# A change to a kernel

A Trainium2 kernel in Tile. Each change is traced through the code before it is run; then its result is given, and at the end why.

## The inputs

From the reference program:

~~~python
D_MODEL = 1024
BATCH = 1
SEQ = 1024
DEPTH = 1
D_MIX = D_MODEL
ATT_HEADS = 8
HEAD_DIM = 64
D_ATT = ATT_HEADS * HEAD_DIM
D_CONV = D_MIX - D_ATT
DILATED_PATTERNS = ((128, 1), (512, 4), (2048, 16))
ROPE_THETA = 500000.0
ROT_DIM = HEAD_DIM // 4
CONV_WIDTH = 31
N_MEM = 256
XATT_HEADS = 4
XATT_HEAD_DIM = D_MODEL // XATT_HEADS
D_FF = 4 * D_MODEL
D_IN = 3 * D_ATT + 2 * D_CONV
EPS = 1e-6
NEG_INF = -1e30
GRID_W = 64
N_ATT_HEADS = 8
ATT_HEAD_DIM = 64
D_ATT_2 = N_ATT_HEADS * ATT_HEAD_DIM
WIN_H_MAX = 8
WIN_W = 16
Q_BLOCK_W = 16
KV_BLOCK_W = Q_BLOCK_W + WIN_W
N_COL_BLOCKS = GRID_W // Q_BLOCK_W
D_REC = D_MODEL
N_REC_BLOCKS = 16
REC_BLOCK = D_REC // N_REC_BLOCKS
CONV_W = 4
LRU_C = 8.0
N_DIR = 2
D_FF_2 = 4 * D_MODEL
D_IN_2 = 3 * D_ATT_2 + 2 * D_REC + 2 * D_MODEL
SPLITS = [int(v) for v in np.cumsum([D_ATT_2, D_ATT_2, D_ATT_2, D_REC, D_REC, D_MODEL])]
_drawn_inputs = setup_inputs
def setup_inputs(seed=0):
    out = dict(first_inputs(seed))
    for name, value in second_inputs(seed + 1).items():
        if name != "x":
            out[name + "_2"] = value
    return out
def setup_inputs(seed=0):
    import zlib
    import numpy as np
    out = dict(_drawn_inputs(seed))
    spreads = {}
    factors = {'norm_mix_g': 4.801,
     'conv_ln_g': 3.589,
     'conv_ln_b': 3.203,
     'norm_x_g': 8.0,
     'norm_mem_g': 8.0,
     'norm_mlp_g': 7.876,
     'rpb_2': 56.895,
     'b_rg_a_2': 28.092,
     'b_rg_i_2': 8.0}
    for name, (base, spread) in spreads.items():
        noise = np.random.default_rng([zlib.crc32(name.encode()), seed]).standard_normal(out[name].shape)
        drawn = base * np.exp(spread * noise) if base else spread * noise
        out[name] = __import__('jax').numpy.asarray(drawn.astype(out[name].dtype))
    for name, factor in factors.items():
        out[name] = (out[name] * factor).astype(out[name].dtype)
    return out
~~~

## The kernel

This version passes the check below. Parts that the changes do not touch are left out, as marked.

~~~python
import math
from collections import deque
from contextlib import ExitStack
import concourse.bass as bass
import concourse.tile as tile
from concourse import mybir
from concourse.masks import make_identity
F32 = mybir.dt.float32
F32R = mybir.dt.float32r
I32 = mybir.dt.int32
BF16 = mybir.dt.bfloat16
AF = mybir.ActivationFunctionType
ALU = mybir.AluOpType
AX = mybir.AxisListType.X
PSUM = bass.MemoryType.PSUM
DRAM = bass.MemoryType.DRAM
P = 128
S = 1024
D = 1024
KT = D // P
NT = S // P
EPS = 1e-6
NEG = -1e30
NW = 12
def fp(ap):
    return ap.bitcast(F32)
class Builder:
    def __init__(self, tc, ctx, ins, out):
        self.tc, self.nc, self.i, self.out = tc, tc.nc, ins, out
        pool = lambda name, **kw: ctx.enter_context(tc.tile_pool(name=name, **kw))
        self.cpool = pool("const", bufs=1)
        self.sm = pool("sm", bufs=8)
        self.slots = pool("slots", bufs=1)
# ... lines 34 to 36 left out
        self.ps2 = pool("ps2", bufs=2, space=PSUM)
# ... lines 38 to 42 left out
        self.banks = 2
        self.added = {}
        self.bg = deque()
    def nm(self, s="t"):
        self.n += 1
        return f"{s}{self.n}"
    def layout(self, ff):
        self.stage.close()
        pool = lambda name, bufs: self.stage.enter_context(self.tc.tile_pool(name=name, bufs=bufs, reuse_waits="tile"))
        self.ff = ff
        if ff == "down":
            self.kpool = [pool("ffd0", 1)]
            self.keeps = [self.kpool[0].tile([P, 2, 512], F32, tag=f"k{q}", name=self.nm("keep")) for q in range(2)]
# ... lines 56 to 59 left out
            self.keeps += [self.kpool[1].tile([P, 2, 512], F32, tag=f"k{q}", name=self.nm("keep")) for q in range(2, 9)]
# ... lines 61 to 70 left out
    def pr(self, name="pr"):
        return (self.prpool if self.ff else self.wk).tile([P, 384], F32, tag="pr", name=self.nm(name), bufs=3)
    def slot(self, i, shape=(P, 1024), dt=F32, name="sl"):
        return self.slots.tile(list(shape), dt, tag=f"s{i}", name=self.nm(name))
    def mm(self):
        self.nmm += 1
        tag = ("mm", "pv", "sc")[self.nmm % self.banks] if self.wide else "mm"
        return self.ps2.tile([P, 512], F32, tag=tag, name=self.nm("mm"))
    def pv(self):
        return self.ps2.tile([P, 512], F32, tag="pv", name=self.nm("pv"))
    def sc(self):
        return self.ps2.tile([P, 512], F32, tag="sc", name=self.nm("sc"))
    def tp(self):
        return self.ps2.tile([P, 512], F32, tag="tp", name=self.nm("tp"))
    def t2k(self, shape=(P, 512), dt=F32):
        return self.wk.tile(list(shape), dt, tag="t2k", name=self.nm("t2k"), bufs=12 if self.ff else 4)
    def ev(self, shape=(P, 512), dt=F32):
        return self.wk.tile(list(shape), dt, tag="ev", name=self.nm("ev"), bufs=2)
    def small(self, n=1, tag="s1", bufs=None):
        return self.sm.tile([P, n], F32, tag=f"{tag}_{n}", name=self.nm("sm"), bufs=bufs or (4 if n < 8 else 2))
    def pump(self, us, after=None):
        with ExitStack() if after is None else self.tc.issue_after(after.ins):
            while self.bg and us > 0:
                cost, fn = self.bg.popleft()
                fn()
                us -= cost
    def drain(self):
        self.pump(1e9)
    def split(self, hi, lo, src, scale=None, eng=None):
        nc = self.nc
        if scale is None:
            nc.scalar.activation(hi, src, AF.Copy)
            (eng or nc.vector).tensor_tensor(out=lo, in0=src, in1=fp(hi), op=ALU.subtract)
        else:
            nc.scalar.activation(hi, src, AF.Copy, scale=scale)
            nc.vector.scalar_tensor_tensor(
                out=lo, in0=src, scalar=scale, in1=fp(hi), op0=ALU.mult, op1=ALU.subtract
            )
    def wtile(self, shape, dt=F32R, name="w"):
        return self.wpool.tile(list(shape), dt, tag="w", name=self.nm(name))
    def w_s(self, *parts):
        tiles = []
        for hf in range(2):
            raw = self.rpool.tile([P, 4, 256], F32, tag="raw", name=self.nm("raw"))
# ... lines 115 to 125 left out
        def get(k, c0, c1):
            hi, lo = tiles[k // 4]
            return hi[:, k % 4, c0:c1], lo[:, k % 4, c0:c1]
        return get
    def w_t(self, w):
        raw = self.rpool.tile([P, 1024], F32, tag="raw", name=self.nm("raw"))
        self.wq.dma_start(out=raw, in_=w)
        hi, lo = self.wtile([P, 1024]), self.wtile([P, 1024])
        self.split(hi, lo, raw)
        return hi, lo
    def mm3(self, ps, pairs):
        nc = self.nc
        n = len(pairs)
        for i, ((sh, sl), (mh, ml)) in enumerate(pairs):
            nc.tensor.matmul(ps, sh, mh, start=(i == 0), stop=False)
            nc.tensor.matmul(ps, sh, ml, start=False, stop=False)
            self.last = nc.tensor.matmul(ps, sl, mh, start=False, stop=(i == n - 1))
    def halves(self, *slots, nk=KT, name="x"):
        n = nk // 2
        res = []
        for s in slots:
            hi = [self.slot(s[q], (P, 2, 512), F32R, name + "h") for q in range(n)]
            lo = [self.slot(s[n + q], (P, 2, 512), F32R, name + "l") for q in range(n)]
            res.append([(hi[k // 2][:, k % 2, :], lo[k // 2][:, k % 2, :]) for k in range(nk)])
        return res
    def gemm_s(self, w, c0, xT, evac, js=(0, 1)):
# ... lines 152 to 165 left out
        with self.tc.high_priority(offset=400):
            for j in js:
                evac(j, pj[j])
    def tok(self, xT, t):
        o = (t % 4) * P
        return [tuple(a[:, o : o + P] for a in x) for x in xT[t // 4]]
    def down(self, h, ts, chunk, ws, tok0=0, scale=None):
        part = lambda c, t: c[:, t * P - tok0 : t * P - tok0 + P] if not isinstance(c, list) else c[t // 4][:, t % 4 * P : t % 4 * P + P]
        for t in ts:
# ... lines 175 to 190 left out
    def transposes(self, dst, srcs):
        for i, s in enumerate(srcs):
            self.nc.tensor.transpose(dst[:, i * P : (i + 1) * P], s, self.ident)
    def rsqrt(self, v, n=1):
        nc = self.nc
        r, t, hv = (self.small(8, f"rs{i}", bufs=4)[:, :n] for i in range(3))
        ts = lambda o, a, s1, s2, p0, p1: nc.vector.tensor_scalar(out=o, in0=a, scalar1=s1, scalar2=s2, op0=p0, op1=p1)
        tt = lambda o, a, q: nc.vector.tensor_tensor(out=o, in0=a, in1=q, op=ALU.mult)
        ts(t.bitcast(I32), v.bitcast(I32), 1, None, ALU.logical_shift_right, ALU.bypass)
        ts(r.bitcast(I32), t.bitcast(I32), -1.0, float(0x5F3759DF), ALU.mult, ALU.add)
        ts(hv, v, -0.5, None, ALU.mult, ALU.bypass)
        for _ in range(3):
            if n == 1:
                nc.vector.scalar_tensor_tensor(out=t, in0=hv, scalar=r, in1=r, op0=ALU.mult, op1=ALU.mult)
            else:
                tt(t, r, hv)
                tt(t, t, r)
            nc.vector.scalar_tensor_tensor(out=r, in0=t, scalar=1.5, in1=r, op0=ALU.add, op1=ALU.mult)
        return r
    def mean_sq(self, out, src, junks=None):
        nc = self.nc
        for t, x in enumerate(src):
            junk = junks[t] if junks else self.t2k((P, 1024), BF16)
            nc.scalar.activation(junk, x, AF.Square, accum_out=out[:, t : t + 1])
        nc.vector.tensor_scalar(out=out, in0=out, scalar1=1.0 / D, scalar2=EPS, op0=ALU.mult, op1=ALU.add)
    def rms(self, src, junks=None):
        ms = self.small(8, "ms", bufs=4)[:, : len(src)]
        self.mean_sq(ms, src, junks)
        return self.rsqrt(ms, len(src))
    def to_T(self, srcs, g0, g, xT, ahead=400):
        o = (g0 % 4) * P
        with self.tc.high_priority(offset=ahead):
            for k in range(KT):
                ps = self.sc() if k % 2 else self.tp()
                self.transposes(ps, [y[:, k * P : (k + 1) * P] for y in srcs])
                hi, lo = xT[g0 // 4][k]
                self.split(hi[:, o : o + 256], lo[:, o : o + 256], ps[:, :256], scale=g[:, k : k + 1])
    def norm_T(self, src, g, xT, n):
        nc = self.nc
        for t0 in range(0, len(src), n):
            xs = src[t0 : t0 + n]
            r = self.rms(xs)
            for t, x in enumerate(xs):
                nc.vector.tensor_scalar(out=x, in0=x, scalar1=r[:, t : t + 1], scalar2=None, op0=ALU.mult)
            for g0 in range(0, len(xs), 2):
                self.to_T(xs[g0 : g0 + 2], t0 + g0, g, xT)
    def raw_T(self, h, g, xT):
        for g0 in range(0, 4, 2):
            self.to_T(h[g0 : g0 + 2], g0, g, xT)
        def rest():
            for g0 in range(4, NT, 2):
                self.to_T(h[g0 : g0 + 2], g0, g, xT, 100)
        self.bg.append((0, rest))
        ms = self.small(NT, "rms8")
        self.mean_sq(ms, h)
        return ms
    def columns(self, name, rows, eng):
        nc = self.nc
        n = sum(r.shape[0] for r in rows)
        raw = self.pr("raw")[:, :P]
# ... lines 251 to 254 left out
        ps = self.tp()
        nc.tensor.transpose(ps[:, :n], raw[:n, :], self.ident[:n, :n])
        t = self.cpool.tile([P, n], F32, name=name)
# ... lines 258 to 263 left out
    def consts(self):
# ... lines 265 to 277 left out
        self.conv_w = c.tile([P, 124], F32, name="conv_wh")
        nc.vector.tensor_scalar(out=self.conv_w, in0=cw, scalar1=0.5, scalar2=None, op0=ALU.mult)
        self.clg_h = c.tile([P, 4], F32, name="clg_h")
        nc.vector.tensor_scalar(out=self.clg_h, in0=self.cln_g, scalar1=0.5, scalar2=None, op0=ALU.mult)
        self.clb_h = c.tile([P, 4], F32, name="clb_h")
        nc.vector.tensor_scalar(out=self.clb_h, in0=self.cln_b, scalar1=0.5, scalar2=None, op0=ALU.mult)
        self.rope = c.tile([P, 2, 8, 8], F32, name="rope")
        nc.gpsimd.dma_start(out=self.rope, in_=i["c_rope"])
def mem_norm(b):
    nc = b.nc
    raw = []
    for t in range(2):
        r = b.slot(29 + t, name="mem")
        nc.sync.dma_start(out=r, in_=b.i["mem"][0, t * P : (t + 1) * P, :])
        raw.append(r)
    tl = [b.slot(20 + n, (P, 4, 256), F32R, "memT") for n in range(4)]
    memT = [(tl[k // 4][:, k % 4, :], tl[2 + k // 4][:, k % 4, :]) for k in range(KT)]
    b.norm_T(raw, b.g_mem, [memT], 2)
    return memT
# ... lines 297 to 313 left out
def mix_part(b):
    nc, i = b.nc, b.i
    w_in = i["w_in"][0]
    b.xk_d = b.dram.tile([4, P, 2, 2, 256], F32, name="xk_d")
    b.xv_d = b.dram.tile([4, P, 2, 2, 256], F32, name="xv_d")
    b.wlo = nc.gpsimd
    xc = i["x"][0].rearrange("(l c) d -> c l d", c=4)
    raw = [b.slot(16 + t, name="x") for t in range(NT)]
# ... lines 322 to 329 left out
    xT = b.halves(range(0, 8), range(8, 16))
# ... lines 331 to 335 left out
        def first():
            acc[m] = b.slot(16 + m, name="acc")
            nc.scalar.activation(acc[m], u[m], AF.Identity, scale=w(15), bias=b.conv_b[:, m : m + 1])
        def tap(k):
            d = k - 15
            lo, hi = max(0, -d), S - max(0, d)
            nc.vector.scalar_tensor_tensor(
                out=acc[m][:, lo:hi], in0=u[m][:, lo + d : hi + d], scalar=w(k), in1=acc[m][:, lo:hi],
                op0=ALU.mult, op1=ALU.add,
            )
# ... lines 346 to 358 left out
                def ev_g(j, ps, m=m):
                    nc.scalar.activation(th[m][:, j * 512 : j * 512 + 512], ps, AF.Tanh, scale=0.5)
                def ev_a(j, ps, m=m):
                    o = u[m].rearrange("p (l c) -> p c l", c=4)[:, 2 * j : 2 * j + 2, :]
                    v3 = lambda a: a.rearrange("p (c l) -> p c l", c=2)
                    nc.vector.scalar_tensor_tensor(
                        out=o, in0=v3(th[m][:, j * 512 : j * 512 + 512]), scalar=1.0, in1=v3(ps),
                        op0=ALU.add, op1=ALU.mult,
                    )
# ... lines 368 to 375 left out
    b.v_d = b.dram.tile([S, 512], F32, name="v_d")
# ... lines 377 to 385 left out
    b.qk_d = b.dram.tile([4, 4, P, S], F32, name="qk_d")
# ... lines 387 to 409 left out
            def stage(p=p, half=half, y=y):
                sl = slice(half * 512, half * 512 + 512)
                for isk in range(2):
                    ps = b.tp()
                    b.transposes(ps, [y[:, t4, isk * P : isk * P + P] for t4 in range(4)])
                    hi, lo = b.t2k(dt=F32R), b.t2k(dt=F32R)
                    b.split(hi, lo, ps, scale=None if isk else 0.125)
                    for s, a in enumerate((hi, lo)):
                        nc.sync.dma_start(out=b.qk_d[p, 2 * isk + s, :, sl], in_=fp(a))
# ... lines 419 to 453 left out
    b.at_d = b.dram.tile([2, 2, 2, P, 2, 512], F32, name="at_d")
    last = []
    def result(p, j, put):
        if p < 3:
            hl = [b.t2k(dt=F32R) for _ in range(2)]
            put(*hl)
            for s in range(2):
                nc.sync.dma_start(out=b.at_d[s, j, p // 2, :, p % 2, :], in_=fp(hl[s]))
            return
        if not last:
            last.extend(b.slot(26 + s, (P, 2, 512), F32R, "att") for s in range(2))
        put(*(a[:, j, :] for a in last))
# ... lines 466 to 493 left out
def dilated_pair(b, p, masks, result):
# ... lines 495 to 498 left out
    def load_head(hh):
        f0, g0 = hh * 64, 64 - hh * 64
        qc[hh] = b.slot((13, 5)[hh], dt=F32R, name="qc")
        kz[hh] = b.wtile([P, 1024]) if hh else b.slot(4, dt=F32R, name="kz")
        kx[hh] = b.slot(6 + hh, dt=F32R, name="kx")
        for dst, own, other in ((qc[hh], 0, 1), (kz[hh], 2, 3), (kx[hh], 3, 2)):
            ld(dst[f0 : f0 + 64, :], own, f0, 64)
            ld(dst[g0 : g0 + 64, :], other, f0, 64)
# ... lines 507 to 516 left out
    O = [b.slot(26 + 2 * (p % 2) + kind, (P, 8, 2, 64), name="o") for kind in range(2)]
# ... lines 518 to 550 left out
        def values(pt, kb):
            if kb == 0 and t % 4 == 0:
                pvs[0] = b.pv().rearrange("p (u n) -> p u n", u=4)
            pv = pvs[0]
            nc.tensor.matmul(pv[:, t % 4, 0:96], pt[:, kb, :], vs[kb][:, vo : vo + 96], start=(kb == 0), stop=(kb == 1))
            if kb == 1 and t % 4 == 3:
                nc.scalar.copy(out=O[kind][:, t - 3 : t + 1, hh, :], in_=pv[:, :, f0 - vo : f0 - vo + 64])
        return scores, values
    attend(b, [unit(hh, kind, t) for hh in range(2) for kind in (1, 0) for t in range(8)], 2, lambda: b.pump(1.2))
    tt = lambda o, a, c, op: nc.vector.tensor_tensor(out=o, in0=a, in1=c, op=op)
    sB, e, wt, wc = (b.small(32, n, bufs=1) for n in ("sB", "un", "wt", "wc"))
    M = b.small(16, "unM", bufs=1)
# ... lines 563 to 586 left out
    for j in range(2):
        at = b.t2k()
        ps = b.tp()
# ... lines 590 to 593 left out
        ps = b.tp()
# ... lines 595 to 597 left out
        result(p, j, lambda hi, lo: b.split(v3(hi), v3(lo), at.rearrange("p (c l) -> p l c", c=4)))
def softmax_probs(b, sc, msk, nm, den, n):
    pr = b.pr("pr")[:, :n]
    b.nc.vector.tensor_tensor_reduce(
        out=sc, in0=sc, in1=msk, scale=-1.0, scalar=3e38, op0=ALU.add, op1=ALU.min, accum_out=nm
    )
    b.nc.scalar.activation(pr, sc, AF.Exp, scale=-1.0, bias=nm, accum_out=den)
    return pr
def transposed(b, pr, nb, on_act):
    tp = b.tp()
    for q in range(nb):
        b.nc.tensor.transpose(tp[:, q * P : q * P + P], pr[:, q * P : q * P + P], b.ident)
        yield
    pt = b.wk.tile([P, 3, P], F32, tag="pt", name=b.nm("pt"), bufs=3)[:, :nb, :]
    src = tp[:, : nb * P].rearrange("p (q n) -> p q n", q=nb)
    if on_act:
        b.nc.scalar.copy(out=pt, in_=src)
    else:
        b.nc.vector.tensor_copy(out=pt, in_=src)
    yield pt
# ... lines 618 to 635 left out
    b.banks = 2
    xT = b.halves(range(0, 8), range(8, 16))
    rr = b.rsqrt(b.raw_T(h, b.g_x, xT), NT)
    lru_consts(b)
    pend = None
# ... lines 641 to 648 left out
        def proj(j):
            xq[j] = tuple(b.slot(24 + (j * 2 + s), (P, 2, 512), F32R, "xq") for s in range(2))
            for m in range(2):
                b.gemm_s(
                    w, m * P, xT, lambda j_, ps: b.split(xq[j_][0][:, m, :], xq[j_][1][:, m, :], ps, scale=0.0625), js=(j,)
                )
                b.drain()
# ... lines 656 to 678 left out
        def values(pT):
            oh, ol = (b.slot(28 + s, (P, 2, 512), F32R, "xo") for s in range(2))
            for m in range(2):
                ps = b.mm()
                b.mm3(ps, [((xv[:, kb, 0, m * P : m * P + P], xv[:, kb, 1, m * P : m * P + P]), pT[kb]) for kb in range(2)])
                b.split(oh[:, m, :], ol[:, m, :], ps)
            return [(oh[:, m, :], ol[:, m, :]) for m in range(2)]
# ... lines 686 to 694 left out
        pend = (values(p1), wo)
    b.down(h, range(4, 8), *pend, tok0=512)
def ff_part(b, h, g, w_up, w_down, side=()):
    b.layout("up")
    hid = b.dram.tile([32, P, S], F32, name=b.nm("hid_d"))
    h_d = b.dram.tile([S, D], F32, name=b.nm("h_d"))
    ff_up(b, h, g, w_up, hid, h_d, side)
    b.layout("down")
    return ff_down(b, h_d, hid, w_down)
def ff_up(b, h, g, w_up, hid, h_d, side):
    nc = b.nc
    side = deque(side)
    tt = lambda o, x, y, op: nc.vector.tensor_tensor(out=o, in0=x, in1=y, op=op)
    def weights(c):
        raw = [b.rpool.tile([P, 4, 256], F32, tag="raw", name=b.nm("wr")) for _ in range(2)]
        for k in range(2):
            b.wq.dma_start(
                out=raw[k],
                in_=w_up[k * 512 : (k + 1) * 512, c * 256 : (c + 1) * 256].rearrange("(k p) n -> p k n", p=P),
            )
        blk = lambda f, k: raw[k][:, :, f * P : (f + 1) * P]
        L = {}
        def part(i, src):
            t = (b.wpool2 if i in (1, 2, 5) else b.wpool).tile([P, 2, 4, P], F32R, tag="w", name=b.nm("w"))
            b.split(t[:, 0], t[:, 1], src)
            L[i] = t[:, 0], t[:, 1]
        s1 = b.t2k((P, 4, P)) if c else b.slot(30, (P, 4, P), name="s")
        part(1, blk(0, 0))
        part(2, blk(0, 1))
        tt(s1, blk(1, 0), blk(1, 1), ALU.add)
        part(5, s1)
        tt(blk(1, 0), blk(0, 0), blk(1, 0), ALU.subtract)
        tt(s1, s1, blk(0, 0), ALU.subtract)
        part(6, s1)
        tt(blk(0, 1), blk(0, 1), s1, ALU.subtract)
        part(3, blk(0, 1))
        part(7, blk(1, 0))
        part(4, blk(1, 1))
        return L
    W = {0: weights(0)}
    r2at = (28, 29, 30, 20)
    tags = {1: range(0, 4), 2: range(4, 8), 3: range(8, 12), 5: range(12, 16), 6: range(24, 28), 7: range(16, 20), 4: r2at}
    X = {i: [None] * 4 for i in tags}
    def xpart(i, k, src):
        t = b.slot(tags[i][k], (P, 2, 512), F32R, "x")
        b.split(t[:, 0], t[:, 1], src)
        X[i][k] = t[:, 0], t[:, 1]
    def normed(t0):
        out = []
        for t in range(t0, t0 + 4):
            if t % 2 == 0:
                ys = [b.slot(12 + t + q, name="xn") for q in range(2)]
                r = b.rms(h[t : t + 2], ys)
            y = ys[t % 2]
            nc.vector.tensor_scalar(out=y, in0=h[t], scalar1=r[:, t % 2 : t % 2 + 1], scalar2=None, op0=ALU.mult)
            nc.gpsimd.dma_start(out=h_d[t * P : (t + 1) * P, :], in_=h[t])
            out.append(y)
        return out
    def turned(xn, k, at):
        r = b.slot(at, (P, 2, 512), name="r")
        for n in range(2):
            ps = (b.tp, b.sc)[n]()
            kk = k + 4 * n
            b.transposes(ps, [y[:, kk * P : (kk + 1) * P] for y in xn])
            nc.scalar.activation(r[:, n], ps, AF.Copy, scale=g[:, kk : kk + 1])
        return r[:, 0], r[:, 1]
    r1 = []
    with b.tc.high_priority(offset=400):
        xn = normed(0)
        for k in range(4):
            r1.append(turned(xn, k, 8 + k))
            xpart(1, k, r1[k][0])
            xpart(2, k, r1[k][1])
    def second():
        with b.tc.high_priority(offset=400):
            xn = normed(4)
            pairs = [b.slot(21 + q, (P, 2, 512), name="t") for q in range(2)]
            ts = [pairs[k // 2][:, k % 2] for k in range(4)]
            r2 = []
            for k in range(4):
                r2.append(turned(xn, k, r2at[k]))
                tt(ts[k], r2[k][0], r1[k][0], ALU.subtract)
                xpart(5, k, ts[k])
            for k in range(4):
                tt(ts[k], r2[k][1], ts[k], ALU.subtract)
                xpart(6, k, ts[k])
            for k in range(4):
                tt(ts[k], r1[k][1], ts[k], ALU.subtract)
            for k in range(4):
                xpart(3, k, r2[k][1])
            for k in range(4):
                tt(r2[k][0], r2[k][1], r2[k][0], ALU.subtract)
                xpart(7, k, r2[k][0])
            for k in range(4):
                xpart(4, k, ts[k])
    banks, sums = {}, {}
    def product(c, i):
        bank = {1: "a", 2: "a", 5: "b", 3: "b", 6: "c", 7: "c", 4: "c"}[i]
        opens = i in (1, 5, 6)
        if opens:
            banks[c, bank] = b.ps2.tile([P, 512], F32, tag={"a": "mm", "b": "pv", "c": "sc"}[bank], name=b.nm("ff"))
        ps = banks[c, bank]
        wh, wl = W[c][i]
        for k in range(4):
            xh, xl = X[i][k]
            for q, (l, r) in enumerate(((wh, xh), (wh, xl), (wl, xh))):
                b.last = nc.tensor.matmul(
                    ps, l[:, k, :], r, start=(opens and k == 0 and q == 0), stop=(k == 3 and q == 2), skip_group_check=True
                )
        with b.tc.high_priority(offset=400):
            if i == 1:
                sums[c, 1] = b.t2k()
                nc.scalar.copy(out=sums[c, 1], in_=ps)
                return
            if i in (5, 6):
                sums[c, i] = b.t2k()
                tt(sums[c, i], ps, sums[c, 1], ALU.add)
                return
            o = b.t2k()
            if i == 2:
                nc.scalar.activation(o, ps, AF.Relu)
                tt(o, o, o, ALU.mult)
            else:
                tt(o, ps, sums[c, {3: 6, 7: 5, 4: 1}[i]], ALU.add)
                nc.vector.scalar_tensor_tensor(out=o, in0=o, scalar=0.0, in1=o, op0=ALU.max, op1=ALU.mult)
            f, j = {2: (0, 0), 3: (0, 1), 7: (1, 1), 4: (1, 0)}[i]
            nc.gpsimd.dma_start(out=hid[2 * c + f, :, j * 512 : (j + 1) * 512], in_=o)
    W[1] = weights(1)
    second()
    order = [(c, i) for i in (1, 2, 5, 6, 3, 7) for c in (0, 1)] + [(0, 4)]
    for c in range(2, 15):
        order += [(c, 1), (c - 1, 4)] + [(c, i) for i in (5, 6, 2, 3, 7)]
    order += [(15, 1), (14, 4), (15, 2)] + [(15, i) for i in (5, 6, 3, 7, 4)]
    work = None
    for c, i in order:
        if i == 1 and 1 <= c < 15:
            W[c + 1] = W.get(c + 1) or weights(c + 1)
            work = side.popleft() if side else None
            if work:
                work[0]()
        product(c, i)
        if i == 6 and work:
            work[1]()
            work = None
def ff_down(b, h_d, hid, w_down):
    nc = b.nc
    C = 16
    tt = lambda o, x, y, op: nc.vector.tensor_tensor(out=o, in0=x, in1=y, op=op)
    lsrc = lambda i, k, c: hid[2 * c + k, :, i * 512 : (i + 1) * 512]
    rsrc = lambda k, n, c: w_down[(2 * c + k) * P : (2 * c + k + 1) * P, n * 512 : (n + 1) * 512]
    def kept(tile):
        ts = [tile(q) for q in range(C // 2)]
        return [ts[c // 2][:, c % 2, :] for c in range(C)]
    slot = lambda i: b.slot(i, (P, 2, 512), name="keep")
    A = kept(slot)
    B = kept(lambda q: slot(8 + q))
    Z = kept(lambda q: slot(24 + q) if q < 7 else b.keeps[8])
    Y = kept(lambda q: b.keeps[q])
    h = [b.slot(16 + t, name="h") for t in range(NT)]
    flow = {}
    state = {"dma": None}
    def dma(dst, src):
        with ExitStack() if state["dma"] is None else b.tc.issue_after(state["dma"].ins):
            state["dma"] = nc.sync.dma_start(out=dst, in_=src)
    def stream(key, src):
        flow[key] = b.xpool.tile([P, 512], F32, tag="x", name=b.nm("x"))
        dma(flow[key], src)
    def residual(c):
        if c % 2 == 0:
            t = c // 2
            dma(h[t], h_d[t * P : (t + 1) * P, :])
    sub, add = ALU.subtract, ALU.add
    prods = [
        dict(s1=[(0, lambda c: lsrc(0, 0, c))], keep=[(A, lambda c: rsrc(0, 0, c))], left=0, right=A,
             to=((0, 0), (0, 1), (1, 0), (1, 1))),
        dict(keep=[(B, lambda c: lsrc(1, 0, c)), (Z, lambda c: lsrc(1, 1, c)), (Y, lambda c: rsrc(0, 1, c))],
             sums=[(Z, B, Z, add), (A, Y, A, sub)], left=Z, right=A, to=((0, 1), (1, 1))),
        dict(s0=[(1, lambda c: lsrc(0, 0, c)), (2, lambda c: rsrc(1, 1, c))],
             sums=[(B, 1, B, sub), (Y, 2, Y, sub)], left=B, right=Y, to=((1, 0), (1, 1))),
        dict(s0=[(3, lambda c: lsrc(0, 0, c))], keep=[(B, lambda c: rsrc(1, 1, c))],
             sums=[(Z, Z, 3, sub), (A, B, A, sub)], left=Z, right=A, to=((0, 1), (1, 0), (1, 1))),
        dict(keep=[(Y, lambda c: lsrc(0, 1, c))], sums=[(Z, Y, Z, sub)], left=Z, right=B, to=((0, 1),)),
        dict(keep=[(Z, lambda c: rsrc(1, 0, c))], left=Y, right=Z, to=((0, 0),)),
        dict(s1=[(4, lambda c: lsrc(1, 1, c))], sums=[(A, Z, A, sub)], left=4, right=A, to=((1, 0),)),
    ]
    steps = [(p, c) for p in prods for c in range(C)]
    at = lambda x, c: x[c] if isinstance(x, list) else flow[x, c]
    parts = {}
    def loads(n, what):
        if n < len(steps):
            p, c = steps[n]
            for key, src in p.get(what, ()):
                if what == "keep":
                    dma(key[c], src(c))
                else:
                    stream((key, c), src(c))
    def sums(n):
        if n < len(steps):
            p, c = steps[n]
            for o, x, y, op in p.get("sums", ()):
                tt(at(o, c), at(x, c), at(y, c), op)
    def divide(n):
        if n < len(steps):
            p, c = steps[n]
            res = []
            for s, (x, pool) in enumerate(((p["left"], b.wpool), (p["right"], b.rpool))):
                if n >= len(steps) - LAST:
                    t = last_parts[2 * (len(steps) - 1 - n) + s]
                else:
                    t = pool.tile([P, 2, 512], F32R, tag="part", name=b.nm("part"))
                b.split(t[:, 0], t[:, 1], at(x, c))
                res.append((t[:, 0], t[:, 1]))
            parts[n] = res
    KEEP, FLOW, SUM, FLOW1, PART, LAST = 13, 11, 8, 5, 2, 3
    last_parts = []
    pend = deque()
    for n in range(-KEEP, len(steps)):
# ... lines 912 to 918 left out
        if n >= 0:
            for _ in range(-(-len(pend) // (C - n % C))):
                pend.popleft()()
        if 0 <= n + PART < len(steps) - LAST:
            divide(n + PART)
        if len(steps) - LAST <= n + LAST < len(steps):
            if not last_parts:
                last_parts += [b.slot(q, (P, 2, 512), F32R, "part") for q in (24, 25, 30)]
                last_parts += [
                    b.kpool[q > 1].tile([P, 2, 512], F32R, tag=f"k{q}", name=b.nm("part")) for q in (0, 1, 8)
# ... lines 929 to 933 left out
        if c == 0:
            ps = [
                b.ps2.tile([P, 512], F32, tag=(("mm", "tp"), ("sc", "pv"))[n // C % 2][q % 2], name=b.nm("fd")) for q in range(4)
            ]
        def products(n, q, c):
            (lh, ll), (rh, rl) = parts[n]
            sl = slice(q * P, (q + 1) * P)
            for x, (l, r) in enumerate(((lh, rh), (lh, rl), (ll, rh))):
                last = nc.tensor.matmul(ps[q], l[:, sl], r, start=(c == 0 and x == 0), stop=(c == C - 1 and x == 2))
            return last
        if n < len(steps) - LAST:
            with b.tc.issue_after(b.last.ins):
                for q in range(4):
                    last = products(n, q, c)
            b.last = last
        elif n == len(steps) - LAST:
            for q in range(4):
                with b.tc.issue_after(b.last.ins):
                    for m in range(n, len(steps)):
                        last = products(m, q, steps[m][1])
                b.last = last
        if c == C - 1:
            def evac(q, i, j, ps=ps):
                t = 4 * i + q
                hs = h[t][:, j * 512 : (j + 1) * 512]
                b.added[t] = tt(hs, hs, ps[q], add)
            pend += [lambda q=q, i=i, j=j, evac=evac: evac(q, i, j) for q in range(4) for i, j in p["to"]]
    with b.tc.high_priority(offset=400):
        while pend:
            pend.popleft()()
    return h
def ff_w(b, w_down, c):
    return [b.w_t(w_down[c * 256 + q * P : c * 256 + (q + 1) * P, :]) for q in range(2)]
def final_norm(b, h, g, out):
    nc = b.nc
    for t in range(NT):
        sq = b.small(2, "fsq")
        for n in range(2):
            junk = b.slot(8 + (2 * t + n) % 8, (P, 512), BF16, "junk")
            nc.scalar.activation(junk, h[t][:, n * 512 : n * 512 + 512], AF.Square, accum_out=sq[:, n : n + 1])
        ms = b.small(1, "fms")
        nc.vector.tensor_scalar(
            out=ms, in0=sq[:, 0:1], scalar1=sq[:, 1:2], scalar2=1.0 / D, op0=ALU.add, op1=ALU.mult
        )
        nc.vector.tensor_scalar(out=ms, in0=ms, scalar1=EPS, scalar2=None, op0=ALU.add)
        r = b.rsqrt(ms)
        for n in range(2):
            sl = slice(n * 512, n * 512 + 512)
            nc.vector.scalar_tensor_tensor(
                out=h[t][:, sl], in0=h[t][:, sl], scalar=r, in1=g[:, sl], op0=ALU.mult, op1=ALU.mult
            )
            (nc.sync, nc.scalar)[n].dma_start(out=out[0, t * P : (t + 1) * P, sl], in_=h[t][:, sl])
def bias_tables(b):
    nc, i = b.nc, b.i
    R1 = b.dram.tile([16, 8, 800], F32, name="rpb1_d")
    R2 = b.dram.tile([8, 16, 8, 544], F32, name="rpb2_d")
    b.bias_d = b.dram.tile([8, 3, P, 2, 384], F32, name="bias_d")
    rap = R2[:, :, :, :]
    pairs = [(n, half, 2 * q) for n in range(3) for half in range(2) for q in range(4)]
    state = {}
    def table():
        tab = b.slot(21, (8, 26, 32), name="tab")
        nc.gpsimd.memset(tab, 0.0)
        nc.gpsimd.dma_start(out=tab[:, 5:20, 0:31], in_=i["rpb_2"][0])
        for k in range(16):
            nc.gpsimd.dma_start(out=R1[k], in_=tab.rearrange("h r c -> h (r c)")[:, 15 - k : 815 - k])
        for r in range(8):
            nc.gpsimd.dma_start(out=R2[r], in_=R1[:, :, 32 * (7 - r) : 32 * (7 - r) + 544])
    def load(k):
        n, half, head = pairs[k]
        if head == 0:
            state["m", k // 4] = b.pr()
            nc.gpsimd.dma_start(out=state["m", k // 4], in_=i["c_maskN"][:, n, half])
        o = rap.offset + head * 544 + 32 - 8 * n + (128 if half else 0)
        state[k] = b.slot(22 + k % 2, (P, 2, 384), name="bt")
        nc.gpsimd.dma_start(out=state[k], in_=bass.AP(rap.tensor, o, [[8 * 544, P], [544, 2], [1, 384]]))
    def add(k):
        n, half, head = pairs[k]
        t, m = state.pop(k), state["m", k // 4]
        for x in range(2):
            nc.gpsimd.tensor_tensor(out=t[:, x], in0=t[:, x], in1=m, op=ALU.add)
            nc.gpsimd.dma_start(out=b.bias_d[head + x, n, :, half], in_=t[:, x])
    def step(k):
        for q in (2 * k - 2, 2 * k - 1):
            if 0 <= q < len(pairs):
                add(q)
    def ahead(k):
        for q in (2 * k, 2 * k + 1):
            if q < len(pairs):
                load(q)
    return [(lambda: None, table)] + [(lambda k=k: step(k), lambda k=k: ahead(k)) for k in range(13)]
def lru_consts(b):
# ... lines 1026 to 1031 left out
    b.conv_w2 = cw
    ts = lambda o, a, s1, s2, p0, p1: nc.vector.tensor_scalar(out=o, in0=a, scalar1=s1, scalar2=s2, op0=p0, op1=p1)
    tt = lambda o, a, q, op: nc.vector.tensor_tensor(out=o, in0=a, in1=q, op=op)
    b.ba_h = c.tile([P, 16], F32, name="ba_h")
    b.bi_h = c.tile([P, 16], F32, name="bi_h")
    ts(b.ba_h, ba, 0.5, None, ALU.mult, ALU.bypass)
    ts(b.bi_h, bi, 0.5, None, ALU.mult, ALU.bypass)
    b.bin_h = c.tile([P, 44], F32, name="bin_h")
    ts(b.bin_h, b.b_in, 0.5, None, ALU.mult, ALU.bypass)
    b.bin_q = c.tile([P, 4], F32, name="bin_q")
    ts(b.bin_q, b.b_in[:, 0:4], 0.125, None, ALU.mult, ALU.bypass)
    tmp = b.pr("sp")
    z, q, q2, acc = (tmp[:, 16 * n : 16 * n + 16] for n in range(4))
    ts(q, lam, -1.0, None, ALU.mult, ALU.bypass)
    tt(z, q, lam, ALU.min)
    nc.scalar.activation(z, z, AF.Exp)
    ts(acc, z, 2.0, None, ALU.add, ALU.bypass)
    nc.vector.reciprocal(out=acc, in_=acc)
    tt(z, z, acc, ALU.mult)
    tt(q2, z, z, ALU.mult)
    ts(acc, q2, 1.0 / 17, 1.0 / 15, ALU.mult, ALU.add)
    for n in (13, 11, 9, 7, 5, 3, 1):
        tt(acc, acc, q2, ALU.mult)
        ts(acc, acc, 1.0 / n, None, ALU.add, ALU.bypass)
    tt(acc, acc, z, ALU.mult)
    ts(q, q, 0.0, None, ALU.max, ALU.bypass)
    nc.vector.scalar_tensor_tensor(out=q, in0=acc, scalar=2.0, in1=q, op0=ALU.mult, op1=ALU.add)
    b.sp2 = c.tile([P, 16], F32, name="sp2")
    b.sp4n = c.tile([P, 16], F32, name="sp4n")
    ts(b.sp2, q, 2.0, None, ALU.mult, ALU.bypass)
    ts(b.sp4n, q, -4.0, None, ALU.mult, ALU.bypass)
def block2(b, h):
    nc, i = b.nc, b.i
    tt = lambda o, a, q, op: nc.vector.tensor_tensor(out=o, in0=a, in1=q, op=op)
    stt = lambda o, a, s, q, p0, p1: nc.vector.scalar_tensor_tensor(out=o, in0=a, scalar=s, in1=q, op0=p0, op1=p1)
    b.x1_d = b.dram.tile([S, D], F32, name="x1_d")
    gf = b.slot(11, name="gf")
    nc.sync.dma_start(out=gf, in_=i["norm_final_g"].partition_broadcast(P))
    xT = b.halves(range(0, 8))
    for g0 in range(0, NT, 2):
        ys = []
        for t in (g0, g0 + 1):
            y = b.slot(12 + t if t < 4 else 22 + t, name="xn")
            v, rr = (b.small(2, n) for n in ("bv", "br"))
            junk = b.t2k((P, 1024), BF16)
            nc.scalar.activation(junk, h[t], AF.Square, accum_out=v[:, 0:1])
            tt(h[t], h[t], gf, ALU.mult)
            junk = b.t2k((P, 1024), BF16)
            nc.scalar.activation(junk, h[t], AF.Square, accum_out=v[:, 1:2])
            nc.vector.tensor_scalar(out=v[:, 0:1], in0=v[:, 0:1], scalar1=1.0 / D, scalar2=EPS, op0=ALU.mult, op1=ALU.add)
            r1 = b.rsqrt(v[:, 0:1])
            tt(rr[:, 0:1], r1, r1, ALU.mult)
            tt(rr[:, 0:1], rr[:, 0:1], v[:, 1:2], ALU.mult)
            nc.vector.tensor_scalar(out=v[:, 1:2], in0=rr[:, 0:1], scalar1=1.0 / D, scalar2=EPS, op0=ALU.mult, op1=ALU.add)
            tt(rr[:, 1:2], b.rsqrt(v[:, 1:2]), r1, ALU.mult)
            nc.vector.tensor_scalar(out=y, in0=h[t], scalar1=rr[:, 1:2], scalar2=None, op0=ALU.mult)
            nc.scalar.activation(h[t], h[t], AF.Copy, scale=r1)
            nc.scalar.dma_start(out=b.x1_d[t * P : (t + 1) * P, :], in_=h[t])
            ys.append(y)
        if g0 < 4:
            b.to_T(ys, g0, b.g_ln1, xT)
        else:
            b.bg.append((0, lambda ys=ys, g0=g0: b.to_T(ys, g0, b.g_ln1, xT, 100)))
    xT += b.halves(range(8, 16))
    b.wlo = nc.gpsimd
    w_in = i["w_in_2"][0]
    b.v2_d = b.dram.tile([S, 512], F32, name="v2_d")
    b.qk2_d = b.dram.tile([4, 4, P, S], F32, name="qk2_d")
    b.th_d = b.dram.tile([16, P, S], F32, name="th_d")
    b.rec_d = b.dram.tile([2, 4, P, 2, 512], F32, name="rec_d")
    b.na_d = b.dram.tile([2, 2, 2, P, 2, 512], F32, name="na_d")
    b.pa_d = b.dram.tile([8, P, S], F32, name="pa_d")
    def v_chunk(n):
        w = b.w_s(w_in[:, 1024 + n * 256 : 1024 + n * 256 + 256])
        bv = b.pr("bv")[:, :256]
        nc.gpsimd.dma_start(out=bv, in_=i["b_in_2"][0, 1024 + n * 256 : 1024 + n * 256 + 256].partition_broadcast(P))
        for t in range(NT):
            ps = b.mm()
            b.mm3(ps[:, :256], [(x, w(k, 0, 256)) for k, x in enumerate(b.tok(xT, t))])
            st = b.pr("st")[:, :256]
            with b.tc.high_priority(offset=400):
                tt(st, ps[:, :256], bv, ALU.add)
            nc.sync.dma_start(out=b.v2_d[t * P : (t + 1) * P, n * 256 : n * 256 + 256], in_=st)
    def qk_chunk(p):
        w = b.w_s(w_in[:, p * P : p * P + P], w_in[:, 512 + p * P : 512 + p * P + P])
        for isk in range(2):
            def ev(j, ps, isk=isk):
                y, hi, lo = b.t2k(), b.t2k(dt=F32R), b.t2k(dt=F32R)
                if isk:
                    nc.scalar.activation(y, ps, AF.Identity, bias=b.b_in[:, 4 + p : 5 + p])
                else:
                    nc.scalar.activation(
                        y.rearrange("p (n r c) -> p r n c", n=4, r=8), ps.rearrange("p (r n c) -> p r n c", r=8, n=4),
                        AF.Identity, bias=b.bin_q[:, p : p + 1], scale=0.125,
                    )
                b.split(hi, lo, y)
                for s, a in enumerate((hi, lo)):
                    nc.sync.dma_start(out=b.qk2_d[p, 2 * isk + s, :, j * 512 : j * 512 + 512], in_=fp(a))
            b.gemm_s(w, isk * P, xT, ev)
    def gate_chunk(q):
        w = b.w_s(w_in[:, 3584 + q * 256 : 3584 + q * 256 + 256])
        for mm in range(2):
            m = 2 * q + mm
            def ev(j, ps, m=m):
                th = b.ev()
                nc.scalar.activation(th, ps, AF.Tanh, scale=0.5, bias=b.bin_h[:, 28 + m : 29 + m])
                nc.scalar.dma_start(out=b.th_d[m, :, j * 512 : j * 512 + 512], in_=th)
            b.gemm_s(w, mm * P, xT, ev)
    GC = math.sqrt(2.0 / math.pi)
    gy, u, done = {}, {}, set()
    def until(step):
        while step not in done:
            b.bg.popleft()[1]()
# ... lines 1145 to 1154 left out
            def ev(j, ps, m=m):
                y, y2 = b.t2k(), b.t2k()
                o = gy[m][:, j * 512 : j * 512 + 512]
                bias = b.b_in[:, 20 + m : 21 + m]
                nc.scalar.activation(y, ps, AF.Identity, bias=bias)
                nc.scalar.activation(y2, ps, AF.Square, bias=bias)
                nc.vector.tensor_scalar(out=y2, in0=y2, scalar1=0.044715, scalar2=1.0, op0=ALU.mult, op1=ALU.add)
                tt(y2, y2, y, ALU.mult)
                nc.scalar.activation(y2, y2, AF.Tanh, scale=GC)
                stt(o, y2, 1.0, y, ALU.add, ALU.mult)
# ... lines 1165 to 1174 left out
            def ev(j, ps, m=m):
                nc.scalar.activation(u[m][:, j * 512 : j * 512 + 512], ps, AF.Identity, bias=b.b_in[:, 12 + m : 13 + m])
# ... lines 1177 to 1179 left out
    def lru_ops(m):
        st = {}
        def conv():
# ... lines 1183 to 1191 left out
            raw = b.rpool.tile([P, 4, P], F32, tag="raw", name=b.nm("raw"))
# ... lines 1193 to 1215 left out
        def chain(dr):
            A, C = st["A"][dr], st["C"][dr]
            B = b.slot((28, 30)[dr], name="lruB")
            E = b.slot(29, name="lruE")
# ... lines 1220 to 1239 left out
        def rec():
            A = st["A"]
            tt(A[0], A[0], A[1], ALU.add)
            for j in range(2):
                sl = slice(j * 512, j * 512 + 512)
                r = b.t2k()
                stt(r, A[0][:, sl], 0.5, gy[m][:, sl], ALU.mult, ALU.mult)
                nc.sync.dma_start(out=b.rec_d[j, m // 2, :, m % 2, :], in_=r)
            done.add(("rec", m))
# ... lines 1249 to 1253 left out
    b.banks = 3
# ... lines 1255 to 1274 left out
    b.banks = 2
# ... lines 1276 to 1281 left out
def nbhd_part(b):
    nc, i = b.nc, b.i
    tt = lambda o, a, q, op: nc.vector.tensor_tensor(out=o, in0=a, in1=q, op=op)
# ... lines 1285 to 1287 left out
    for p in range(4):
        V = [b.slot(22 + q, (P, 2, 4, P), name="nV") for q in range(2)]
# ... lines 1290 to 1293 left out
        O = b.slot(30, (P, 8, 2, 64), name="nO")
# ... lines 1295 to 1316 left out
            def scores():
                if n == 0:
                    pvs["den", hh, half] = b.small(4, "nden")
                sc = b.sc()
                nc.tensor.matmul(sc[:, :384], qs[:, qt], keys(kz), start=True, stop=False)
                nc.tensor.matmul(sc[:, :384], qs[:, qt], keys(kx), start=False, stop=True)
                bt = bias[(0, 1, 1, 2)[n]][:, 1 - half, :]
                return softmax_probs(b, sc[:, :384], bt, b.small(1, "nnm"), pvs["den", hh, half][:, n : n + 1], 384)
# ... lines 1325 to 1352 left out
def load_halves(b, s0, s1, nk, src, name):
    n = nk // 2
    res = []
    for j, s in enumerate((s0, s1)):
        ts = [[b.slot(s[a * n + q], (P, 2, 512), F32R, name) for q in range(n)] for a in range(2)]
        for q in range(n):
            for a in range(2):
                b.nc.sync.dma_start(out=fp(ts[a][q]), in_=src[a, j, q])
        res.append([(ts[0][k // 2][:, k % 2, :], ts[1][k // 2][:, k % 2, :]) for k in range(nk)])
    return res
def natt_part(b):
    nc, i = b.nc, b.i
    att = load_halves(b, (24, 25, 26, 27), (28, 29, 22, 23), 4, b.na_d, "na")
    for q in range(4):
        raw = b.rpool.tile([P, 4, 256], F32, tag="raw", name=b.nm("raw"))
# ... lines 1368 to 1373 left out
            def ev(j, ps, m=m):
                th = (b.ev, b.t2k)[j]()
                sl = slice(j * 512, j * 512 + 512)
                nc.sync.dma_start(out=th, in_=b.th_d[m, :, sl])
                nc.vector.scalar_tensor_tensor(out=th, in0=th, scalar=1.0, in1=ps, op0=ALU.add, op1=ALU.mult)
                nc.sync.dma_start(out=b.pa_d[m, :, sl], in_=th)
            b.gemm_s(w, mm * P, att, ev)
def merge_part(b):
    nc, i = b.nc, b.i
    rec = b.halves(range(0, 8), range(8, 16), name="rec")
    for j in range(2):
        for q in range(4):
            raw = b.rpool.tile([P, 2, 512], F32, tag="raw", name=b.nm("raw"))
# ... lines 1387 to 1400 left out
            def ev(j, ps, m=m, mh=mh, ml=ml):
                th, pa = b.t2k(), b.t2k()
                sl = slice(j * 512, j * 512 + 512)
                nc.sync.dma_start(out=th, in_=b.th_d[8 + m, :, sl])
                nc.sync.dma_start(out=pa, in_=b.pa_d[m, :, sl])
                nc.vector.scalar_tensor_tensor(out=th, in0=th, scalar=1.0, in1=ps, op0=ALU.add, op1=ALU.mult)
                nc.vector.tensor_tensor(out=pa, in0=pa, in1=th, op=ALU.add)
                b.split(mh[:, sl], ml[:, sl], pa, scale=0.5)
# ... lines 1409 to 1420 left out
def build(tc, ins, out, stop=None):
    with ExitStack() as ctx:
        b = Builder(tc, ctx, ins, out)
        b.ident = b.cpool.tile([P, P], F32, name="ident")
# ... lines 1425 to 1478 left out
_INS = [
# ... lines 1480 to 1484 left out
def kernel(**inputs):
# ... lines 1486 to 1492 left out
    for n, a in data.items():
        a = np.ascontiguousarray(a)
        arrays[f"in_{n}_dram"] = a
        args[n] = nc.dram_tensor(f"in_{n}_dram", a.shape, mybir.dt.from_np(a.dtype), kind="ExternalInput").ap()
    out = nc.dram_tensor("out_0_dram", (1, S, D), F32, kind="ExternalOutput").ap()
# ... lines 1498 to 1502 left out
~~~

## The check

Each version is built for the chip and then run in the instruction-level simulator with its race detector on. The run must end, and the outputs must be finite and agree with the reference within bounds. A version can fail by a data race, a semaphore race, a deadlock, NaN or inf, wrong values, a read of memory that it has not written, or a refusal by the build. The simulator fills memory that was never written with NaN and refuses most reads of bytes that still belong to an earlier tile. Tile gives a tile its slot at its first write; tiles of one tag take their slots in the order in which the code first writes them, while other ready work may be reordered; a deadlock over slots is found when the kernel is built.

## Change 1, to the kernel above

~~~diff
--- before.py
+++ after.py
@@ -769,25 +769,31 @@
         with b.tc.high_priority(offset=400):
             xn = normed(4)
             pairs = [b.slot(21 + q, (P, 2, 512), name="t") for q in range(2)]
-            ts = [pairs[k // 2][:, k % 2] for k in range(4)]
-            r2 = []
+            t1 = [pairs[k // 2][:, k % 2] for k in range(4)]
+            t23 = []
             for k in range(4):
-                r2.append(turned(xn, k, r2at[k]))
-                tt(ts[k], r2[k][0], r1[k][0], ALU.subtract)
-                xpart(5, k, ts[k])
+                gs = [g[:, k + 4 * n : k + 4 * n + 1] for n in range(2)]
+                ps = b.tp(), b.sc()
+                for n in range(2):
+                    b.transposes(ps[n], [y[:, (k + 4 * n) * P : (k + 4 * n + 1) * P] for y in xn])
+                t23.append(b.slot(r2at[k], (P, 2, 512), name="t"))
+                t2 = t23[k][:, 0]
+                nc.vector.scalar_tensor_tensor(out=t1[k], in0=ps[0], scalar=gs[0], in1=r1[k][0], op0=ALU.mult, op1=ALU.subtract)
+                nc.vector.scalar_tensor_tensor(out=t2, in0=ps[1], scalar=gs[1], in1=t1[k], op0=ALU.mult, op1=ALU.subtract)
+                nc.scalar.activation(t23[k][:, 1], ps[1], AF.Copy, scale=gs[1])
+                xpart(5, k, t1[k])
             for k in range(4):
-                tt(ts[k], r2[k][1], ts[k], ALU.subtract)
-                xpart(6, k, ts[k])
+                xpart(6, k, t23[k][:, 0])
             for k in range(4):
-                tt(ts[k], r1[k][1], ts[k], ALU.subtract)
+                tt(t1[k], t23[k][:, 0], r1[k][0], ALU.subtract)
+                tt(t23[k][:, 0], r1[k][1], t23[k][:, 0], ALU.subtract)
             for k in range(4):
-                xpart(3, k, r2[k][1])
+                xpart(3, k, t23[k][:, 1])
             for k in range(4):
-                tt(r2[k][0], r2[k][1], r2[k][0], ALU.subtract)
-                xpart(7, k, r2[k][0])
+                xpart(7, k, t1[k])
             for k in range(4):
-                xpart(4, k, ts[k])
-    banks, sums = {}, {}
+                xpart(4, k, t23[k][:, 0])
+    banks, sums, stored = {}, {}, []
     def product(c, i):
         bank = {1: "a", 2: "a", 5: "b", 3: "b", 6: "c", 7: "c", 4: "c"}[i]
         opens = i in (1, 5, 6)
@@ -818,24 +824,25 @@
                 tt(o, ps, sums[c, {3: 6, 7: 5, 4: 1}[i]], ALU.add)
                 nc.vector.scalar_tensor_tensor(out=o, in0=o, scalar=0.0, in1=o, op0=ALU.max, op1=ALU.mult)
             f, j = {2: (0, 0), 3: (0, 1), 7: (1, 1), 4: (1, 0)}[i]
-            nc.gpsimd.dma_start(out=hid[2 * c + f, :, j * 512 : (j + 1) * 512], in_=o)
+            stored.append(nc.gpsimd.dma_start(out=hid[2 * c + f, :, j * 512 : (j + 1) * 512], in_=o))
     W[1] = weights(1)
-    second()
     order = [(c, i) for i in (1, 2, 5, 6, 3, 7) for c in (0, 1)] + [(0, 4)]
     for c in range(2, 15):
         order += [(c, 1), (c - 1, 4)] + [(c, i) for i in (5, 6, 2, 3, 7)]
     order += [(15, 1), (14, 4), (15, 2)] + [(15, i) for i in (5, 6, 3, 7, 4)]
     work = None
-    for c, i in order:
+    for n, (c, i) in enumerate(order):
+        if n == 4:
+            second()
         if i == 1 and 1 <= c < 15:
             W[c + 1] = W.get(c + 1) or weights(c + 1)
             work = side.popleft() if side else None
-            if work:
-                work[0]()
         product(c, i)
-        if i == 6 and work:
-            work[1]()
-            work = None
+        if work and i in (4, 3):
+            with b.tc.issue_after(stored[-1].ins):
+                work[i == 3]()
+            if i == 3:
+                work = None
 def ff_down(b, h_d, hid, w_down):
     nc = b.nc
     C = 16
@@ -958,15 +965,19 @@
                 hs = h[t][:, j * 512 : (j + 1) * 512]
                 b.added[t] = tt(hs, hs, ps[q], add)
             pend += [lambda q=q, i=i, j=j, evac=evac: evac(q, i, j) for q in range(4) for i, j in p["to"]]
-    with b.tc.high_priority(offset=400):
-        while pend:
-            pend.popleft()()
+    b.late = {4 + q: add for q, add in enumerate(pend)}
     return h
+def finish(b, t, after):
+    if t in b.late:
+        with b.tc.high_priority(offset=400), b.tc.issue_after(after.ins):
+            b.late.pop(t)()
 def ff_w(b, w_down, c):
     return [b.w_t(w_down[c * 256 + q * P : c * 256 + (q + 1) * P, :]) for q in range(2)]
 def final_norm(b, h, g, out):
     nc = b.nc
+    last = None
     for t in range(NT):
+        finish(b, t, last)
         sq = b.small(2, "fsq")
         for n in range(2):
             junk = b.slot(8 + (2 * t + n) % 8, (P, 512), BF16, "junk")
@@ -979,7 +990,7 @@
         r = b.rsqrt(ms)
         for n in range(2):
             sl = slice(n * 512, n * 512 + 512)
-            nc.vector.scalar_tensor_tensor(
+            last = nc.vector.scalar_tensor_tensor(
                 out=h[t][:, sl], in0=h[t][:, sl], scalar=r, in1=g[:, sl], op0=ALU.mult, op1=ALU.mult
             )
             (nc.sync, nc.scalar)[n].dma_start(out=out[0, t * P : (t + 1) * P, sl], in_=h[t][:, sl])
@@ -1068,30 +1079,37 @@
     gf = b.slot(11, name="gf")
     nc.sync.dma_start(out=gf, in_=i["norm_final_g"].partition_broadcast(P))
     xT = b.halves(range(0, 8))
-    for g0 in range(0, NT, 2):
+    last = None
+    for g0 in range(0, NT, 4):
         ys = []
-        for t in (g0, g0 + 1):
+        v, rr = (b.small(8, n) for n in ("bv", "br"))
+        for q in range(4):
+            t = g0 + q
+            finish(b, t, last)
+            junk = b.t2k((P, 1024), BF16)
+            nc.scalar.activation(junk, h[t], AF.Square, accum_out=v[:, q : q + 1])
+            last = tt(h[t], h[t], gf, ALU.mult)
+            junk = b.t2k((P, 1024), BF16)
+            nc.scalar.activation(junk, h[t], AF.Square, accum_out=v[:, 4 + q : 5 + q])
+        v0, v1, rr = v[:, 0:4], v[:, 4:8], rr[:, 0:4]
+        nc.vector.tensor_scalar(out=v0, in0=v0, scalar1=1.0 / D, scalar2=EPS, op0=ALU.mult, op1=ALU.add)
+        r1 = b.rsqrt(v0, 4)
+        tt(rr, r1, r1, ALU.mult)
+        tt(rr, rr, v1, ALU.mult)
+        nc.vector.tensor_scalar(out=v1, in0=rr, scalar1=1.0 / D, scalar2=EPS, op0=ALU.mult, op1=ALU.add)
+        tt(rr, b.rsqrt(v1, 4), r1, ALU.mult)
+        for q in range(4):
+            t = g0 + q
             y = b.slot(12 + t if t < 4 else 22 + t, name="xn")
-            v, rr = (b.small(2, n) for n in ("bv", "br"))
-            junk = b.t2k((P, 1024), BF16)
-            nc.scalar.activation(junk, h[t], AF.Square, accum_out=v[:, 0:1])
-            tt(h[t], h[t], gf, ALU.mult)
-            junk = b.t2k((P, 1024), BF16)
-            nc.scalar.activation(junk, h[t], AF.Square, accum_out=v[:, 1:2])
-            nc.vector.tensor_scalar(out=v[:, 0:1], in0=v[:, 0:1], scalar1=1.0 / D, scalar2=EPS, op0=ALU.mult, op1=ALU.add)
-            r1 = b.rsqrt(v[:, 0:1])
-            tt(rr[:, 0:1], r1, r1, ALU.mult)
-            tt(rr[:, 0:1], rr[:, 0:1], v[:, 1:2], ALU.mult)
-            nc.vector.tensor_scalar(out=v[:, 1:2], in0=rr[:, 0:1], scalar1=1.0 / D, scalar2=EPS, op0=ALU.mult, op1=ALU.add)
-            tt(rr[:, 1:2], b.rsqrt(v[:, 1:2]), r1, ALU.mult)
-            nc.vector.tensor_scalar(out=y, in0=h[t], scalar1=rr[:, 1:2], scalar2=None, op0=ALU.mult)
-            nc.scalar.activation(h[t], h[t], AF.Copy, scale=r1)
+            last = nc.vector.tensor_scalar(out=y, in0=h[t], scalar1=rr[:, q : q + 1], scalar2=None, op0=ALU.mult)
+            nc.scalar.activation(h[t], h[t], AF.Copy, scale=r1[:, q : q + 1])
             nc.scalar.dma_start(out=b.x1_d[t * P : (t + 1) * P, :], in_=h[t])
             ys.append(y)
-        if g0 < 4:
-            b.to_T(ys, g0, b.g_ln1, xT)
-        else:
-            b.bg.append((0, lambda ys=ys, g0=g0: b.to_T(ys, g0, b.g_ln1, xT, 100)))
+        for g in (g0, g0 + 2):
+            if g < 4:
+                b.to_T(ys[g : g + 2], g, b.g_ln1, xT)
+            else:
+                b.bg.append((0, lambda ys=ys[g - 4 : g - 2], g=g: b.to_T(ys, g, b.g_ln1, xT, 100)))
     xT += b.halves(range(8, 16))
     b.wlo = nc.gpsimd
     w_in = i["w_in_2"][0]
~~~

### Trace

1. Hunks in order.
- `second()`: drops `turned`. VectorE reads tp/sc PSUM directly into `t1` (slots 21, 22) and `t23` (slots 28, 29, 30, 20), with new algebra.
- `stored` records the hid stores.
- `second()` moves to n == 4; side work moves to i = 4 and i = 3 under `issue_after`.
- `ff_down`: the final evacuations are deferred into `b.late`, run by `finish`.
- `final_norm` calls `finish` and records `last`.
- `block2`: groups of 4, `small(8)` tiles, `rsqrt(.,4)`, new `ys` slices.

2. Algebra. Let a, b = r1[k][0], r1[k][1], and c, d = scaled ps[0], ps[1].
- Old: X5 = c−a, X6 = d−(c−a), X3 = d, X7 = d−c, X4 = b−X6.
- New: t1 = c−a gives X5; t2 = d−t1 gives X6; `t23[:,1]` = d gives X3.
- `t1 = t2 − a` = d−c+a−a = d−c gives X7; `t23[:,0] = b − t2` gives X4.
All five agree up to fp32 rounding. The overwrites follow the X5 and X6 splits in trace order.

3. Operands. Each `scalar_tensor_tensor` has one PSUM tensor input, one SBUF input and an SBUF pointer scalar, all from partition 0; `split` with a scale has the same form. VectorE and ScalarE both read ps[1]; Tile serialises two engines in one bank of one tile. The four transposes fill all 512 columns before the reads.

4. Does moving `second()` cause a slot cycle? At n = 0..3 the order is (0,1), (1,1), (0,2), (1,2), which need only X[1] and X[2], written earlier. X[5] is first read at n = 4, after `second()`.
- PSUM: products so far hold tag mm twice. `second()` uses tp and sc; banks "c" (sc) open at n = 6, later in trace order.
- `normed(4)` passes `ys` as junks, so it takes no t2k.
- At (1,1), `W.get(2) or weights(2)` now traces before `second()`. Its wpool tiles may wait on W[0] tiles, released by products 6, 3, 7, 4 that need `second()`. `second()` uses neither wpool nor rpool, and its tags are slots, small and ps2. `weights(2)` s1 is t2k (12 bufs). Tile reorders ready work, so a blocked split does not hold `second()`.
- X4 goes to slots 28, 29, 30, 20. Each waits only on `t23[k]` of the same tag, read by `xpart(4, k, t23[k][:, 0])` itself. Source and destination share tag `s28` with bufs=1.

5. That last point needs a check. In the old code `xpart(4, k, ts[k])` read slots 21/22 and wrote slot r2at[k], whose tenant r2[k] had finished its reads in xparts 3 and 7. In the new code:
- `t23.append(b.slot(r2at[k], (P, 2, 512), name="t"))` takes tag s28 for k = 0.
- `tags = {... 4: r2at}`, so `xpart(4, 0, t23[0][:, 0])` runs `t = b.slot(tags[4][0], ...)`, again tag s28.
- `self.slots = pool("slots", bufs=1)`, and `slot()` passes no `bufs`, so the tag has one slot.
- `split` issues `nc.scalar.activation(hi, src, AF.Copy)`, which writes the new tile t and reads t23[0]. It then issues `tensor_tensor(out=lo, in0=src, in1=fp(hi))`, which also reads t23[0].

The new tile gets its slot at its first write, the activation. The slot is freed only when t23[0] is released, which depends on all its accessors, including that activation and the following subtract. The activation waits for a release that waits for the activation. The same holds for k = 1, 2, 3 on s29, s30 and s20.

Is there an in-place escape? The two are distinct tiles made by separate `tile()` calls. The lo half also needs src after hi is written into `t[:, 0]`, the very bytes of `t23[:, 0]`. No printed line aliases them or adds a second slot. The `reuse_waits="tile"` option belongs to the pools from `layout`, not to `slots`. The cycle is independent of the schedule, and a deadlock over slots is found at build. It arises in the first `ff_part` call.

6. Side work. The items are [(noop, table), (step0, ahead0) … (step12, ahead12)], 14 in all, popped at c = 1..14.
- c = 1: work is popped at n = 1. (0,3) calls work[1] = table and clears it.
- c = 2..14: (c−1,4) calls work[0], then (c,3) calls work[1].
- c = 15: nothing is popped and work is None.
`stored[-1]` exists because i = 3 and i = 4 always append. Each step(k) follows ahead(k−1), so the reads have writers. `table` uses slot 21, and at (0,3) it is traced after `second()`, whose `t1` is released after xpart 7. Slot 22 is first loaded at c = 2, later still. No fault here.

7. `b.late`. The last product has `to=((1, 0),)`, so pend gains four entries, q = 0..3, for t = 4..7. Earlier entries are drained by `-(-len(pend) // (C - n % C))`, which at n%C = 15 pops everything left. The keys 4..7 therefore match.
- `finish(b, 4, last)` in `final_norm` has `last` from t = 3.
- In `block2`, t = 4 has `last` from the `tensor_scalar` of t = 3.
- For t < 4 nothing is in `b.late`, so None is never dereferenced.
The last product index is 6, even, so the held banks are mm, tp, mm, tp. In `block2`, `to_T` for g = 0 and 2 allocates tp before the late adds are traced. It waits on releases by the adds for t = 5 and 7, which follow `last` on VectorE and need no `to_T` output. Reordering can resolve this. Whether anything in `build` reads h between `ff_down` and these functions lies in lines left out.

8. `block2` shapes. `v` has columns 0..7 all written by accum_out before use. `rsqrt` returns tag rs0_8 with 4 bufs, and r1 and the second result are both live, which fits. `ys[g:g+2]` for g = 0, 2 and `ys[g-4:g-2]` for g = 4, 6 give 0:2 and 2:4, which is correct. The slots for y are 12..15 and 26..29, unchanged. Two 32-byte tags with 2 bufs replace two padded to 32 bytes with 4 bufs, so there is no growth.

9. Weighing. The algebra, side work and indices close. The held tp banks of step 7 are at most a possible stall. The self-wait of step 5 is certain: `xpart(4, k, t23[k][:, 0])` needs the single slot held by its own source. The build should report a slot deadlock before any simulation.

Verdict before the run: it deadlocks (chance of passing: 4 in 100).

### Result

The version deadlocked.

~~~text
DeadlockException: Deadlock detected!
Tile keep2136_11237 (needed by I-11268, InstDMACopy from kernel.py::865) is waiting for a slot of tag 's0' of pool 'slots' (bufs=1); all of that tag's slots are held by x1723_8592.
Tile x1808_8941 (needed by I-8942, InstActivation from kernel.py::102) is waiting for a slot of tag 's28' of pool 'slots' (bufs=1); all of that tag's slots are held by t1782_8839.
Tile x1809_8944 (needed by I-8945, InstActivation from kernel.py::102) is waiting for a slot of tag 's29' of pool 'slots' (bufs=1); all of that tag's slots are held by t1786_8856.
Tile x1810_8947 (needed by I-8948, InstActivation from kernel.py::102) is waiting for a slot of tag 's30' of pool 'slots' (bufs=1); all of that tag's slots are held by t1790_8873.
Tile x1811_8950 (needed by I-8951, InstActivation from kernel.py::102) is waiting for a slot of tag 's20' of pool 'slots' (bufs=1); all of that tag's slots are held by t1794_8890.
Tile wr1849_9265 (needed by I-9267, InstDMACopy from kernel.py::711) is waiting for a slot of tag 'raw' of pool 'ffr' (bufs=2); all of that tag's slots are held by wr1826_9120, wr1827_9121.
Tile ff1841_9196 (needed by I-9197, InstMatmult from kernel.py::807) is waiting for a slot of tag 'sc' of pool 'ps2' (bufs=2); all of that tag's slots are held by ff1816_8983, ff1818_8998.
If the tiles on a line above must be live at the same time, raise bufs= for their tag or give some of them another tag.
  line 1516, in kernel: with tile.TileContext(nc) as tc:
~~~

## Trying a fix

Step 5 of the trace found this fault. The lines for x1808_8941, x1809_8944, x1810_8947 and x1811_8950 name tags s28, s29, s30 and s20, held by t1782_8839, t1786_8856, t1790_8873 and t1794_8890. A repair must read X4's source from slots 21 and 22.

~~~diff
--- before.py
+++ after.py
@@ -786,12 +786,12 @@
                 xpart(6, k, t23[k][:, 0])
             for k in range(4):
-                tt(t1[k], t23[k][:, 0], r1[k][0], ALU.subtract)
-                tt(t23[k][:, 0], r1[k][1], t23[k][:, 0], ALU.subtract)
+                tt(t1[k], r1[k][1], t23[k][:, 0], ALU.subtract)
+                tt(t23[k][:, 0], t23[k][:, 0], r1[k][0], ALU.subtract)
             for k in range(4):
                 xpart(3, k, t23[k][:, 1])
             for k in range(4):
-                xpart(7, k, t1[k])
+                xpart(7, k, t23[k][:, 0])
             for k in range(4):
-                xpart(4, k, t23[k][:, 0])
+                xpart(4, k, t1[k])
     banks, sums, stored = {}, {}, []
     def product(c, i):
~~~

X4 = b - t2 is now formed in `t1`, before t2 is overwritten by d - c for X7. The tenants of s28, s29, s30 and s20 end with the X3 and X7 splits, so the X4 splits can take those slots. No tile or byte is added. The s0, raw and sc waits should follow from the missing X4. The remaining risk is a second deadlock from the delayed adds that hold tag tp, or from the left-out lines; the printed order shows no cycle. Chance of passing: 84 in 100.

The patched version passed the check.

The run confirms that the patch cures the fault with the rest of the change intact. The patched version was not run on a chip. "A repair must read X4's source from slots 21 and 22" is too narrow: a source in any slot would do if no X4 split then waits for itself, directly or through another split, and the X4 tiles could also go to other slots that are free by then. Each X4 split now waits for the X3 and X7 splits that read `t23[k]`, as it waited before the change for those that read `r2[k]`.

## Why change 1 failed

A tile on a `bufs=1` tag keeps its slot until all its accessors are done, and a new tile of that tag takes the slot at its first write, so an instruction must not read the old tenant while it makes that first write to the new one. The rule comes from the stated slot rules, `bufs=1` and the message. Before the change, `xpart(4, k, ts[k])` read slots 21 and 22, and xparts 3 and 7 were the last readers of the `r2at` tenants.

On a chip. The build stops while the instructions are being ordered, so no program exists and nothing reaches a chip.

On a chip. The build stops while the instructions are being ordered, so no program exists and nothing reaches a chip.

The trace in hindsight. Step 5 decided it. Step 4's "X[5] is first read at n = 4" and step 7's keys 4..7 recount correctly, and step 4's "`second()` uses neither wpool nor rpool, and its tags are slots, small and ps2" holds. Step 7's doubt about held tp banks delaying `to_T`, and about `build` reading h in left-out lines, is settled as no failure in the simulator: the patched version keeps `b.late` and `finish` unchanged. Step 4's claim that a blocked `weights(2)` does not hold `second()` rested on left-out pool definitions; the patched version keeps that move too and passes.

To carry over. When a change moves an intermediate into a tile on a `bufs=1` tag, list every later `tile()` of that tag and check that anything that the instruction first writing it waits for can run without the current tenant's slot being freed; above all, that first write must not read the current tenant.
